# A change to a kernel

A Trainium2 kernel in raw Bass. Each change is traced through the code before it is run; then its result is given, and at the end why.

## The inputs

From the reference program:

~~~python
D_MODEL = 1024
BATCH = 1
SEQ = 512
DEPTH = 2
GRID_W = 64
CTX_LEN = 256
N_MIXERS = 2
N_MLA_LAYERS = (DEPTH + 1) // 2
N_GDN_LAYERS = DEPTH // 2
DEEPNORM_ALPHA = (2.0 * DEPTH) ** 0.25
DEEPNORM_BETA = (8.0 * DEPTH) ** -0.25
N_MOD = 6
LN_EPS = 1e-5
RMS_EPS = 1e-6
MLA_HEADS = D_MODEL // 128
MLA_Q_RANK = D_MODEL // 2
MLA_KV_RANK = D_MODEL // 4
MLA_NOPE = 128
MLA_ROPE = 64
MLA_V = 128
MLA_IN_W = MLA_Q_RANK + MLA_KV_RANK + MLA_ROPE
MLA_SCALE = (MLA_NOPE + MLA_ROPE) ** -0.5
Q_BLOCK = 128
ROPE_THETA = 10000.0
GDN_K_HEADS = D_MODEL // 128
GDN_V_HEADS = 2 * GDN_K_HEADS
GDN_DK = 128
GDN_DV = 128
GDN_KW = GDN_K_HEADS * GDN_DK
GDN_VW = GDN_V_HEADS * GDN_DV
GDN_QKV_W = 2 * GDN_KW + GDN_VW
GDN_IN_W = GDN_QKV_W + GDN_VW + 4 * GDN_V_HEADS
GDN_CONV = 5
CHUNK = 64
D_FF = int(math.ceil(8 * D_MODEL / 3 / 256)) * 256
N_MIXERS_2 = 3
EXPAND = 2
E_WIDTH = EXPAND * D_MODEL
HEAD_DIM = 128
N_Q_HEADS = E_WIDTH // HEAD_DIM
N_KV_HEADS = max(1, N_Q_HEADS // 4)
def setup_inputs(seed=0):
    out = dict(first_inputs(seed))
    for name, value in second_inputs(seed + 1).items():
        if name != "x":
            out[name + "_2"] = value
    return out
def setup_inputs(seed=0):
    import zlib
    import numpy as np
    out = dict(_drawn_inputs(seed))
    spreads = {}
    factors = {'ctx': 3.332,
     'b_mod': 6.288,
     'ln1_b': 4.061,
     'ln2_b': 3.774,
     'mla_q_norm': 8.0,
     'mla_kv_norm': 8.0,
     'gdn_norm': 8.0,
     'ctx_2': 8.0,
     'c_ctx_2': 5.061,
     'ada_b_2': 8.0,
     'attn_w_in_2': 2.947,
     'attn_sink_2': 8.0,
     's5_w_in_2': 4.284,
     's5_lam_re_2': 64.0,
     's5_lam_im_2': 64.0,
     's5_log_step_2': 64.0,
     's5_b_re_2': 64.0,
     's5_b_im_2': 64.0,
     's5_c_re_2': 64.0,
     's5_c_im_2': 64.0,
     's5_d_2': 4.739,
     's5_glu_w_2': 8.0,
     's5_glu_b_2': 64.0}
    for name, (base, spread) in spreads.items():
        noise = np.random.default_rng([zlib.crc32(name.encode()), seed]).standard_normal(out[name].shape)
        drawn = base * np.exp(spread * noise) if base else spread * noise
        out[name] = jnp.asarray(drawn.astype(out[name].dtype))
    for name, factor in factors.items():
        out[name] = (out[name] * factor).astype(out[name].dtype)
    return out
~~~

## The kernel

This version passes the check below. Parts that the changes do not touch are left out, as marked.

~~~python
import numpy as np
import concourse.bass as bass
from concourse import mybir
F32 = mybir.dt.float32
ACT = mybir.ActivationFunctionType
ALU = mybir.AluOpType
AX = mybir.AxisListType
D = 1024
LAT, CTX = 512, 256
T = LAT + CTX
KD = D // 128
GRID_W = 64
# ... lines 13 to 20 left out
LATS = ((0, 512),)
# ... lines 22 to 34 left out
PRODUCTS = [
    ("q_up", 4, 2), ("k_up", 2, 2), ("v_up", 2, 2), ("mla_out", 8, 2),
    ("ffn_in0", 8, 2), ("ffn_out0", KF, 1),
    ("gdn_q", 8, 2), ("gdn_kv", 8, 2), ("gdn_ba", 8, 1), ("gdn_z", 8, 2), ("gdn_out", 16, 1), ("ffn_in1", 8, 2), ("ffn_out1", KF, 1),
    ("att_qk", 8, 2), ("att_v", 8, 2), ("att_z", 8, 2), ("att_out", 16, 1),
    ("s5_in", 8, 2), ("s5_glu", 16, 1), ("s5_z", 8, 2), ("s5_out", 16, 1),
]
# ... lines 42 to 48 stand in the diff
        self.ring = f("ring", 2, SLOT)
        self.tmp = f("tmp", 2, 2, T)
        self.mod = f("mod", 144, 4)
        self.vec = f("vec", ins["vecs"].shape[1])
# ... lines 53 to 55 left out
        self.fold = f("fold", 2, KD, 2)
# ... lines 57 to 59 left out
        self.spill = nc.dram_tensor("spill", (128, KD * T), F32, kind="Internal").ap().rearrange("p (k t) -> p k t", k=KD)
        self.area_size = (nc.sbuf_bytes_remaining // 4) - 40
        self.area = f("area", self.area_size)
        self.P = nc.alloc_psum_tensor("P", [128, 4, 1024], F32)
        self.ring_ready = [self.sem(f"ring_ready{s}") for s in range(2)]
        self.mm_done = self.sem("mm_done")
        self.live = []
# ... lines 67 to 72 left out
    def sem(self, name):
        self.sems += 1
        got = self.nc.alloc_semaphore(f"{name}_{self.sems}")
        self.live.append(got)
# ... lines 77 to 83 stand in the diff
            self.spent = []
# ... lines 85 to 97 left out
    def prefetch(self, sp, name):
# ... lines 99 to 102 left out
        at = self.first[order[i]]
        for g in range(min(2, self.ins["w_" + order[i]].shape[0])):
            sp.wait_ge(self.mm_done, at + g - 1)
# ... lines 106 to 108 left out
def stream(c, sp, name, ahead=True, more=None, flat=False):
    at, groups = c.first[name], c.ins["w_" + name].shape[0]
    def body(g, s, first):
        if not first:
            sp.wait_ge(c.mm_done, g + (at - 1))
# ... lines 114 to 121 left out
    if ahead:
        c.prefetch(sp, name)
class GdnQueries:
# ... lines 125 to 130 stand in the diff
        for g in range(2, self.groups):
            sp.wait_ge(c.mm_done, self.at + g - 1)
# ... lines 133 to 136 left out
    def tensor(self, pe):
        c, at, (a, b) = self.c, self.at, LATS[0]
        for g in range(self.groups):
# ... lines 140 to 142 left out
            if g >= 2:
                pe.wait_ge(self.act_done, g - 1)
            if g == 0:
# ... lines 146 to 157 stand in the diff
        self.head.scalar(eng)
        for g in range(self.groups):
            eng.wait_ge(c.mm_done, g + (self.at + 1))
# ... lines 161 to 167 stand in the diff
                self.late(g - 1)
    def scalar_last(self, eng):
        eng.wait_ge(self.vec_done, self.groups)
        self.late(self.groups - 1)
# ... lines 172 to 178 stand in the diff
        for g in range(self.groups - 1):
            self.conv(dve, g)
    def vector_last(self, dve):
        self.conv(dve, self.groups - 1)
def dense(c, name, x, segs, act, vec=None, act_frees=True, pool=None, vector=None, mods=None, late=None, pe_first=None, settle=None, head=None, start=None):
    nc = c.nc
    kt, per = c.shape_of(name)
    at, groups = c.first[name], c.ins["w_" + name].shape[0]
    act_done, vec_done = c.sem(name + "_act_done"), c.sem(name + "_vec_done")
    freed = act_done if act_frees else vec_done
    c.vec_done = vec_done
    with c.block() as block:
        @block.sync
        def _(sp):
            if start:
                start(sp)
            def more(sp, g):
# ... lines 196 to 278 left out
    for part, to in enumerate((cos, sin)):
        sp.dma_start(to, c.ins[tabs[0]][:, LAT * part:LAT * part + LAT]).then_inc(landed, 16)
def dense_tokens(c, name, x, width, out, turn, rope=None):
    nc = c.nc
    kt, _ = c.shape_of(name)
    at, groups = c.first[name], c.ins["w_" + name].shape[0]
    copied, partner, turned, kept, done, laid = (
        c.sem(f"{name}_{n}") for n in ("copied", "partner", "turned", "kept", "turn_done", "laid"))
# ... lines 287 to 290 left out
    with c.block() as block:
# ... lines 292 to 346 left out
        def _(dve):
            dve.wait_ge(landed, 48)
            for n in range(blocks):
# ... lines 350 to 352 left out
                nc.vector.tensor_tensor(c.tmp[:, n % 2, 0, 0:LAT], spare[n % 2], sin, ALU.mult).then_inc(turned, 1)
                dve.wait_ge(turned, n + 1)
                dve.wait_ge(kept, n + 1)
                nc.vector.tensor_tensor(y[:, n, 0:LAT], y[:, n, 0:LAT], c.tmp[:, n % 2, 0, 0:LAT], ALU.add).then_inc(done, 1)
def split(x, n):
    return x.rearrange("p (b m) -> p b m", b=2)[:, :, 0:n]
def split_flat(x):
# ... lines 360 to 367 stand in the diff
    at, groups = c.first[name], c.ins["w_" + name].shape[0]
    plain = 1 if head else 0
    sem = lambda what: c.sem(f"{name}_{what}")
    act_done, vec_done = sem("act_done"), sem("vec_done")
    freed = act_done if act_frees else vec_done
    c.vec_done = vec_done
# ... lines 374 to 376 left out
    mixed, whole = sem("mixed"), sem("whole")
    t1, t2, t3, t4 = sums
    e1, e5, e7 = parts
    b11, b12, b21, b22 = (x[:, q * i:q * i + q, n * j:n * j + n] for i in range(2) for j in range(2))
    wide = lambda slot, i: c.ring[:, slot, 128 * q * i:128 * q * (i + 1)].rearrange("p (a b) -> p a b", a=2)
# ... lines 382 to 392 stand in the diff
            if ahead:
                ahead.sync(sp)
            if start:
                start(sp)
            def more(sp, g):
# ... lines 398 to 475 left out
        def _(eng):
# ... lines 477 to 483 left out
            def finish(g, s, first):
                if plain and first and s == 0:
                    eng.wait_ge(c.mm_done, at + 1)
                else:
                    eng.wait_ge(whole, g + (1 - plain))
                if vec and not first:
                    eng.wait_ge(vec_done, g - 1)
                if norm and g >= 2:
                    eng.wait_ge(norm.gathered, 2 * g - 3)
                last = None
                for j in range(2):
                    last = act(g, j, tile(s, j), c.tmp[:, s, j, :]) or last
                last.then_inc(act_done, 1)
                if late and not (first and s == 0):
                    eng.wait_ge(vec_done, g)
                    late(g - 1)
            def body(g, s, first):
# ... lines 501 to 510 left out
                eng.wait_ge(seven_p, g + (1 - plain))
# ... lines 512 to 528 left out
                norm.scalar_last(eng, 0)
            for g in range(groups):
# ... lines 531 to 537 stand in the diff
            if late:
                eng.wait_ge(vec_done, groups)
                late(groups - 1)
        @block.vector
        def _(dve):
# ... lines 543 to 548 left out
            def sums_of(g, s, first):
                slot = (at + s) % 2
                a11, a12, a21, a22 = (wide(slot, i) for i in range(4))
                fresh = first and s == plain
                dve.wait_ge(c.ring_ready[slot], landed(g, s))
                if not fresh:
                    dve.wait_ge(s_used, g - plain)
# ... lines 556 to 579 left out
            def finish(g, s, first):
                if not (plain and first and s == 0):
                    dve.wait_ge(c.mm_done, g + (at + 1))
                    tt(bank(s, 1, 0), bank(s, 1, 0), e1, ALU.add).then_inc(whole, 1)
                if vec:
                    dve.wait_ge(act_done, g + 1)
                    last = None
                    for j in range(2):
                        last = vec(g, j, tile(s, j), c.tmp[:, s, j, :]) or last
                    last.then_inc(vec_done, 1)
# ... lines 590 to 612 left out
            def last_group(g, s):
# ... lines 614 to 625 left out
                dve.wait_ge(c.mm_done, at + g + 1)
                norm.add(dve, k + 1, 0, bank(s, 1, 0))
                dve.wait_ge(vec_done, g)
# ... lines 629 to 644 left out
            if norm:
                if mods:
# ... lines 647 to 658 stand in the diff
    cols = 128 * q
    at, w = c.first[name], c.ins["w_" + name]
    groups = w.shape[0] // 2
    zero, odd = at % 2, (at + 1) % 2
    sem = lambda what: c.sem(f"{name}_{what}")
    act_done, vec_done = sem("act_done"), sem("vec_done")
    c.vec_done = vec_done
# ... lines 666 to 668 left out
    a11_in, a21_in, mixed, whole = (sem(f) for f in ("a11_in", "a21_in", "mixed", "whole"))
    t1, t2, t3, t4 = sums
    e1, e5, e7 = parts
    s1, s2, s4 = three
# ... lines 673 to 679 stand in the diff
        def _(sp):
            if start:
                start(sp)
            for g in range(groups):
                if g:
# ... lines 685 to 691 left out
                    sp.wait_ge(c.mm_done, at + 2 * g - 1)
# ... lines 693 to 708 left out
        def _(pe):
# ... lines 710 to 717 left out
            for g in range(groups):
                if g:
                    pe.wait_ge(a11_in, 16 * g)
                else:
# ... lines 722 to 727 stand in the diff
                    pe.wait_ge(t1_made, len(t1))
# ... lines 729 to 743 left out
                product(bank(g, 0, 0), a12, rows(b21), False).then_inc(c.mm_done, 1)
# ... lines 745 to 748 left out
                pe.sem_inc(c.mm_done, 1)
            if norm:
                pe.wait_ge(act_done, groups - 1)
                norm.sums(pe, (0, (2, 2)), (1, (3, 3)))
        @block.scalar
        def _(eng):
            copy = lambda o, i: nc.scalar.activation(o, i, ACT.Copy)
            def finish(g):
                eng.wait_ge(whole, g + 1)
                if vec and g >= 2:
                    eng.wait_ge(vec_done, g - 1)
# ... lines 760 to 769 stand in the diff
                if norm and g == 2:
                    if back:
                        eng.wait_ge(back, 16)
                    norm.prescale(eng, 2 * groups - 2)
                eng.wait_ge(one_p, g + 1)
                copy(e1, bank(g, 0, 0)).then_inc(one_k, 1)
# ... lines 776 to 799 left out
        def _(dve):
            tt = nc.vector.tensor_tensor
            def spread(runs, a, b, made, wait=None):
                k = 0
                for r in runs:
                    m = r.shape[1]
                    pick = lambda y: y[:, k:k + m, :] if not isinstance(y, list) else y[0][:, k:k + m, :]
                    tt(r, pick(a), pick(b), ALU.subtract).then_inc(made, 1)
                    k += m
# ... lines 809 to 815 stand in the diff
                    dve.wait_ge(a21_in, 16 * g)
                    dve.wait_ge(five_p, g)
# ... lines 818 to 826 stand in the diff
                    dve.wait_ge(c.ring_ready[zero], tile_in(0))
# ... lines 828 to 896 left out
            if mods:
                mods.finish(dve)
            if norm:
                last_group(groups - 1)
# ... lines 901 to 907 stand in the diff
        (self.squared, self.gathered, self.scaled, self.grown, self.squared_last, self.heaped, self.gathered_last, self.folded,
# ... lines 909 to 918 stand in the diff
    def part(self, hf):
# ... lines 920 to 923 left out
    def square(self, act, g):
        act.wait_ge(self.c.vec_done, g + 1)
        self.c.nc.scalar.activation(self.c.tmp[:, g % 2, :, 0:self.width], self.c.h[:, 2 * g:2 * g + 2, 0:self.width], ACT.Square
                                    ).then_inc(self.squared, 1)
    def gather(self, eng, tt, g):
        a, b = (self.c.tmp[:, g % 2, j, 0:self.width] for j in range(2))
        more = self.more[:, 0:self.width]
        eng.wait_ge(self.squared, g + 1)
        if g == 0:
            tt(more, a, b, ALU.add).then_inc(self.gathered, 1)
            return
        eng.wait_ge(self.gathered, 2 * g - 1)
        tt(more, more, a, ALU.add).then_inc(self.gathered, 1)
        eng.wait_ge(self.gathered, 2 * g)
        tt(more, more, b, ALU.add).then_inc(self.gathered, 1)
# ... lines 939 to 943 left out
        mods = lambda at: c.mod[:, at:at + KD, self.fold[0]:self.fold[0] + e]
        gain, shift = (c.vec[:, VEC_AT[x]:VEC_AT[x] + KD] for x in (self.gain, self.shift))
# ... lines 946 to 973 left out
        more = self.more[:, a:b]
# ... lines 975 to 1008 left out
        mean, square, root = (self.c.token[:, n, 0:self.tiles] for n in range(3))
# ... lines 1010 to 1023 left out
    def __init__(self, c, name, norm, gain, shift, parts, ctx=None, to=None):
        self.c, self.norm, self.width, self.gain, self.shift, self.parts, self.ctx = c, norm, norm.width, gain, shift, parts, ctx
        self.unit, self.arrive, self.got, self.settled = (c.sem(f"{name}_{n}") for n in ("unit", "arrive", "got_ctx", "settled"))
        self.to = c.h if to is None else to
# ... lines 1028 to 1035 left out
        h, V, norm = self.c.h, self.c.nc.vector, self.norm
# ... lines 1037 to 1058 left out
    def scalar(self, act):
        c = self.c
        if self.ctx is not None:
            act.wait_ge(self.got, 16)
        for k in range(KD):
            act.wait_ge(self.unit, k + 1)
            for e, (a, b) in enumerate(self.parts):
                last = c.nc.scalar.activation(c.u[:, k, a:b], c.h[:, k, a:b], ACT.Identity, scale=self.scale(e, k), bias=self.bias(e, k))
            if self.ctx is not None:
                scale, add = self.ctx
                last = c.nc.scalar.activation(c.u[:, k, LAT:T], c.h[:, k, LAT:T], ACT.Identity, scale=scale(k), bias=add(k))
            last.then_inc(self.arrive, 1)
def settle_norm(c, head, done=None):
# ... lines 1072 to 1094 left out
class Again:
    def __init__(self, c, name, scale, add):
        self.c, self.scale, self.add = c, scale, add
        self.arrive = c.sem(name + "_arrive")
    def scalar(self, act):
        c = self.c
        for k in range(KD):
            c.nc.scalar.activation(c.u[:, k, 0:LAT], c.h[:, k, 0:LAT], ACT.Identity, scale=self.scale(k), bias=self.add(k)
                                   ).then_inc(self.arrive, 1)
    def vector(self, dve):
        pass
def attention(c, name, rounds, per, window, q, k, v, out, at, scale, rope=None, sink=None, pool_work=None):
    nc = c.nc
    ahead, slots = 4, 5
# ... lines 1109 to 1129 left out
    width = lambda n: 128 * len(units[n][3])
# ... lines 1131 to 1136 left out
    with c.block() as block:
# ... lines 1138 to 1165 left out
                last.then_inc(sem["turned"], 1)
# ... lines 1167 to 1187 left out
                    act.wait_ge(sem["turned"], n - slots + 1)
# ... lines 1189 to 1191 left out
                act.wait_ge(sem["turned"], n + 1)
# ... lines 1193 to 1207 left out
        def _(dve):
# ... lines 1209 to 1231 left out
            def finish(n):
                dve.wait_ge(sem["prob"], n + 1)
                nc.vector.reciprocal(small[:, n % slots, 6:7], small[:, n % slots, 2:3]).then_inc(sem["inv"], 1)
# ... lines 1235 to 1247 left out
def gdn_scratch(c):
    dram = lambda name, *shape: c.nc.dram_tensor(name, shape, F32, kind="Internal").ap()
    c.gdn = {"nt": dram("gdn_nt", 16, 128, 1536), "at": dram("gdn_at", 8, 4, 128, 512), "kt": dram("gdn_kt", 8, 128, 768),
# ... lines 1251 to 1259 stand in the diff
        for t in range(6):
            for k in range(KD):
                last = c.nc.tensor.matmul(self.pba[:, t, :], c.u[:, k, 128 * t:128 * t + 128], c.ring[:, slot, 64 * k:64 * k + 64],
                                          start=k == 0, stop=k == KD - 1)
        last.then_inc(c.mm_done, 1)
    def keep(self, act):
        act.wait_ge(self.c.mm_done, self.first + 1)
        self.c.nc.scalar.activation(self.ba[:, :, :], self.pba, ACT.Copy)
def gdn_prepare(c, qkv, cols, at):
# ... lines 1269 to 1272 left out
    N = 6 * 32
    masks = qkv[:, 4:7, LAT:T]
    shift = qkv[:, 7, LAT:T]
# ... lines 1276 to 1281 left out
    rs = c.u[:, :, :].rearrange("p a b -> p (a b)")
    stat = c.stat[:, :, :].rearrange("p a b -> p (a b)")
    rsq = lambda i: rs[:, 1280 * (i % 4):1280 * (i % 4) + 1280]
    PF = c.P[:, :, :].rearrange("p a b -> p (a b)")
    sums = [PF[:, 1536 * n:1536 * n + T + LAT] for n in range(2)]
    pba, pg = PF[:, 3072:3072 + 384].rearrange("p (t n) -> p t n", t=6), PF[:, 3584:3584 + 4 * 96]
# ... lines 1288 to 1417 left out
def gdn_heads(c, qkv, cols, at, gain):
# ... lines 1419 to 1421 left out
    tmp = c.tmp[:, :, :, :].rearrange("p a b c -> p (a b c)")
    cut = lambda x, a, n: x[:, a:a + n]
# ... lines 1424 to 1441 left out
    NB = [cut(ring, 1024 * n, 1024)[0:96].rearrange("p (r c) -> p r c", r=32) for n in range(2)]
# ... lines 1443 to 1449 left out
    ms, rs = c.view(at + 3328, 8), c.view(at + 3336, 8)
# ... lines 1451 to 1454 left out
    PF = c.P[:, :, :].rearrange("p a b -> p (a b)")
    bank = lambda n, w=512, o=0: PF[:, 512 * n + o:512 * n + o + w]
# ... lines 1457 to 1476 left out
    chain, turned = sem("solve"), sem("solved")
    zeroed, h_back = sem("zeroed"), sem("h_back")
# ... lines 1479 to 1481 left out
    msq, mean, root, inv, unit, turn_o, kept_o, made = (
        sem(n) for n in ("msq", "mean", "root", "inv", "unit", "turn_o", "kept_o", "made"))
# ... lines 1484 to 2050 left out
    used = [0] * len(spaces)
# ... lines 2052 to 2124 left out
def s5_mixer(c):
    nc = c.nc
    NB, H, CH, CX = 16, 8, S5_CHUNKS, S5_CTX
    CL = CH - CX
    at = c.first["s5_in"]
# ... lines 2130 to 2133 left out
    rest = 2 * S5_HALF
# ... lines 2135 to 2145 left out
    NF = 14
    turn = [x for b in range(NB - NF) for x in (("y", b), ("k", NF + b))] + [("y", b) for b in range(NB - NF, NB)]
# ... lines 2148 to 2159 left out
    bank = lambda n: c.P[:, n // 2, 512 * (n % 2):512 * (n % 2) + 512]
# ... lines 2161 to 2163 left out
    parted, cleared, apart_used = S("parted"), S("cleared"), S("apart_used")
    spilled, const, skipped, in_kept, b_done, b_kept, chain, reloaded = (
        S(n) for n in ("spilled", "const", "skipped", "in_kept", "b_done", "b_kept", "chain", "reloaded"))
# ... lines 2167 to 2522 left out
CONDS = 34 * T
MOD_SLOT = 28160
# ... lines 2525 to 2551 left out
    before = [sum(len(mod_conds(m)) for m in range(lo, n)) for n in range(lo, hi + 1)]
# ... lines 2553 to 2558 left out
    def vector(eng):
        for n in range(lo, hi):
            i = n - lo
            eng.wait_ge(landed[i % len(slots)], 16 * (i // len(slots) + 1))
            for k, cc in enumerate(mod_conds(n)):
                if i or k:
                    eng.wait_ge(made, before[i] + k)
                mod_product(c, n, cc, slots[i % len(slots)], junk).then_inc(made, 1)
        mod_finish(c, eng, lo, hi, made, before[-1])
    return pool, vector
class ModStream:
    def __init__(self, c, name, lo, groups, fresh=None, hold=None, each=2):
        self.c, self.lo, self.groups, self.fresh, self.hold, self.each = c, lo, groups, fresh, hold, each
        self.landed = [c.sem(f"{name}_mod_landed{s}") for s in range(2)]
        self.made, self.ready = c.sem(name + "_mod_made"), c.sem(name + "_mod_ready")
        self.slots = [c.view(MOD_SLOT, D), c.stat[:, :, :].rearrange("p a b -> p (a b)")[:, 0:D]]
        self.count = 0
# ... lines 2576 to 2601 left out
    def finish(self, dve):
        mod_finish(self.c, dve, self.lo, self.lo + self.each * self.groups, self.made, self.count)
# ... lines 2604 to 2608 left out
VEC_AT = {}
# ... lines 2610 to 2614 left out
def opening(c, lat, k_rope):
# ... lines 2616 to 2620 left out
    conds = c.view(CONDS, 2, D)
    first_w = [c.view(D * n, D) for n in range(16)]
    junk = flat(c.stat[:, :, :])[:, 0:D]
    tmp = c.tmp[:, :, :, :].rearrange("p a b c -> p (a b c)")
    weights = [c.ring[:, n % 2, 1024 * (n // 2):1024 * (n // 2) + 1024] for n in range(4)] + [tmp[:, 1024 * n:1024 * n + 1024] for n in range(3)]
    sq = [c.stat[:, 0, :], c.stat[:, 1, :], c.view(MOD_SLOT, T), c.view(24832, T)]
    rs = [c.view(19 * T, T), c.view(20 * T, T)]
    base, eps = c.view(25600, 16), c.eps[:, 0:1]
    N, K = 128, S5_POW
# ... lines 2630 to 2640 left out
    turned = take(16, N)
# ... lines 2642 to 2708 left out
            def tile(n, segs=BOTH):
                pe.wait_ge(w_in[n], 16)
                pe.wait_ge(kept, n - 3)
                for a, b in segs:
                    for k in range(KD):
                        last = mmul(c.P[:, n - 4, a:b], weights[n][:, 128 * k:128 * k + 128], u[:, k, a:b], start=k == 0, stop=k == KD - 1)
                if segs[-1][1] == T:
                    last.then_inc(mm, 1)
# ... lines 2717 to 2888 left out
def program(nc, ins, out):
    c = Core(nc, ins)
    P = c.P
    act_fn, vec_fn = nc.scalar.activation, nc.vector
    h, u, area = c.h, c.u, c.view
    vcol = lambda name: (lambda k: c.vec[:, VEC_AT[name] + k:VEC_AT[name] + k + 1])
# ... lines 2895 to 2901 stand in the diff
        def act(g, j, ps, tmp):
            if sums and len(conds) == 1:
                return act_fn(split_tile(tmp[:, 0:LAT].unsqueeze(1)), split(ps, LAT // 2), ACT.Copy,
                              scale=c.mod[:, bass.ds(g * per + (j + gate), 1), conds[0]:conds[0] + 1].rearrange("p a b -> p (a b)"))
            if sums:
                for cc, (a, b), at_ in ((conds[0], (0, 384), 0), (conds[0], (384, LAT), 512), (conds[1], (LAT, T), 640)):
                    last = act_fn(tmp[:, a:b], ps[:, at_:at_ + b - a], ACT.Copy,
                                  scale=c.mod[:, bass.ds(g * per + (j + gate), 1), cc:cc + 1].rearrange("p a b -> p (a b)"))
                return last
            for cc, (a, b) in zip(conds, ((0, LAT), (LAT, T))):
                last = act_fn(tmp[:, a:b], ps[:, a:b], ACT.Copy, scale=c.mod[:, bass.ds(g * per + (j + gate), 1), cc:cc + 1].rearrange("p a b -> p (a b)"))
            return last
        def vec(g, j, ps, tmp):
            w = T if len(conds) > 1 else LAT
            hk, heap = h[:, one(g * per + j), 0:w], c.heap[:, 0:w].unsqueeze(1)
            if back and isinstance(g, int) and g + j == 0:
                vec_fn.wait_ge(h_back, 16)
            vec_fn.scalar_tensor_tensor(out=hk, in0=hk, scalar=ALPHA, in1=tmp[:, 0:w].unsqueeze(1), op0=ALU.mult, op1=ALU.add
                                        ).then_inc(mixed, 1)
            vec_fn.wait_ge(mixed, g * per + (j + 1))
            if isinstance(g, int) and g + j == 0:
                last = vec_fn.tensor_copy(heap, hk)
            else:
                if j:
                    vec_fn.wait_ge(heaped, g + 1)
                else:
                    vec_fn.wait_ge(c.vec_done, g)
                last = vec_fn.tensor_tensor(heap, heap, hk, ALU.add)
            if j < per - 1:
                last.then_inc(heaped, 1)
# ... lines 2932 to 2938 stand in the diff
        w = T if len(conds) > 1 else LAT
        def act(g, j, ps, tmp):
            return act_fn(tmp[:, 0:w], ps[:, 0:w], ACT.Silu if j == 0 else ACT.Copy)
        def vec(g, j, ps, tmp):
            if j == 0:
                return None
            other = c.tmp[:, g_slot[0], 0, 0:w]
            return vec_fn.tensor_tensor(hidden[:, one(g), 0:w], other.unsqueeze(1), tmp[:, 0:w].unsqueeze(1), ALU.mult)
# ... lines 2947 to 2958 left out
        def product_split(g, j, ps, tmp):
# ... lines 2960 to 2962 left out
            if spill and g == KF - KD:
                vec_fn.wait_ge(spill[1], 16)
            return vec_fn.tensor_tensor(split_tile(hidden[:, one(g), 0:w]), split_tile(pairs_first[0][:, 0:w].unsqueeze(1)),
# ... lines 2966 to 2974 stand in the diff
        return [area(at + n * i, n) for i in range(3)]
    def cut(x, at, q, n):
        return x[:, at:at + q * n].rearrange("p (k t) -> p k t", t=n)
    flat_u = u.rearrange("p k t -> p (k t)")
    def three_in_u(q):
        return [flat_u[:, T + 128 * q * n:T + 128 * q * (n + 1)] for n in range(3)]
    def parts_in_stat(n):
        return [flat_stat[:, n * i:n * i + n] for i in range(3)]
# ... lines 2983 to 2986 left out
        def vec(g, j, ps, tmp):
            d = dst[:, one(g * 2 + j), 0:2 * n]
            return vec_fn.tensor_tensor(d, d, tmp[:, 0:2 * n].unsqueeze(1), ALU.mult)
# ... lines 2990 to 2994 left out
        def vec(g, j, ps, tmp):
            d = dst[:, one(g * 2 + j), 0:w]
            return vec_fn.tensor_tensor(d, d, tmp[:, 0:w].unsqueeze(1), ALU.mult)
# ... lines 2998 to 3003 left out
    early = mod_stage(c, "q_up", 16, 36, mod_slots, flat_stat[:, 0:D])
    dense(c, "q_up", lat, BOTH, lambda g, j, ps, tmp: act_fn(q_all[:, one(g * 2 + (j + 1)), :], ps[:, 0:T].unsqueeze(1), ACT.Copy),
          pool=early[0], vector=early[1], settle=lambda sp: sp.wait_ge(c.s5_stored, 48))
    late = mod_stage(c, "k_up", 36, 42, mod_slots, flat_stat[:, 0:D])
# ... lines 3008 to 3022 left out
    norm = Norm(c, "ln1_0", T, 16, (0, 1), u[:, 7, :], "ln1_g0", "ln1_b0", 24, (0, 1))
# ... lines 3024 to 3027 left out
    def make_norm(*which, **more):
        def make():
            c.clear_sems()
            norms[:] = [Norm(c, *which, **more)]
            norms[0].ctx_in = c.sem("ctx_in")
            return norms[0]
        return make
    aside = hidden[:, KF - KD:KF, :]
    head = Head(c, "ln1_0", norm, vcol("ln1_g0"), vcol("ln1_b0"), BOTH, to=aside)
    spilled = c.sem("ffn_in0_spilled")
    flat_h = h.rearrange("p k t -> p (k t)")
    sums = [flat_h[:, 1536 * n:1536 * n + 1536].rearrange("p (k t) -> p k t", k=4) for n in range(3)]
    three = [flat_h[:, 4608 + 512 * n:5120 + 512 * n].rearrange("p (a b) -> p a b", a=2) for n in range(3)]
    def put_aside(sp):
        sp.wait_ge(head.settled, 1)
        sp.dma_start(c.spill, aside).then_inc(spilled, 16)
    feed_forward(0, (0, 1), BOTH, hidden,
                 (lambda pool: s5_tables(c, pool, [area(KF * T, 7840)], 3, 8), None),
                 mods=ModStream(c, "ffn_in0", 50, KF, each=1), head=head,
                 sums=([sums[0], sums[1], u[:, 0:4, T // 2:T], sums[2]], three),
# ... lines 3048 to 3054 stand in the diff
    at = 32 * T
    cols = area(at, 8, 6, 6, 2, 2) if False else None
    cols_flat = area(at, 1152)
# ... lines 3058 to 3061 left out
    def convolved(first, segs):
        w = segs[-1][1]
        tapped = c.sem(f"gdn_tapped{first}")
        def raw_rows(g, j, ps, tmp):
# ... lines 3066 to 3068 left out
        def short_conv(g, j, ps, tmp):
# ... lines 3070 to 3084 left out
        def silu(g):
# ... lines 3086 to 3088 left out
    raw_rows, short_conv, silu = convolved(0, LATS)
    spilled = c.sem("gdn_q_spilled")
    def put_aside(sp):
        sp.wait_ge(head.settled, 1)
        sp.dma_start(c.spill[:, :, 0:LAT], h[:, :, 0:LAT]).then_inc(spilled, 16)
    queries = GdnQueries(c, u, raw_rows, short_conv, silu, head, put_aside)
# ... lines 3095 to 3101 stand in the diff
    gdn_prepare(c, qkv, cols, at)
    gdn_heads(c, qkv, cols, at, c.vec[:, VEC_AT["gdn_norm"]:VEC_AT["gdn_norm"] + 1])
    c.clear_sems()
# ... lines 3105 to 3121 stand in the diff
    head.got = norm.ctx_in
    qk = area(0, 20, T)
    v2 = area(20 * T, 6, 512)
# ... lines 3125 to 3136 left out
    attention(c, "att", 4, 4, True,
# ... lines 3138 to 3140 left out
              out=lambda i, j, t: qk[:, i * 4 + j, 128 * t:128 * t + 128],
              at=24 * T, scale=ATT_SCALE,
# ... lines 3143 to 3152 stand in the diff
    p, y5 = area(0, 16, LAT), area(S5_HALF, 16, LAT)
    def glu_act(g, j, ps, tmp):
        at = VEC_AT["s5_glu_b"] + 2 * g + j
# ... lines 3156 to 3158 left out
    dense_big(c, "s5_glu", p, LAT // 2, glu_act, [[area(20480 + 2048 * n, 8, 256)] for n in range(4)], parts_in_stat(LAT // 2),
# ... lines 3160 to 3169 stand in the diff
    b = w.reshape(k // 128, 128, n // (per * width), per, width)
    return np.ascontiguousarray(b.transpose(2, 1, 3, 0, 4)).reshape(n // (per * width), 128, -1)
# ... lines 3172 to 3179 left out
    for name, width, half in (("mla", 64, 16), ("att", 128, 32)):
# ... lines 3181 to 3196 left out
    before, after, open_ = np.where(b >= a, 0, -1e30), np.where(b <= a, 0, -1e30), np.zeros((128, 128))
# ... lines 3198 to 3243 left out
    vec = {"sink": np.broadcast_to(x["attn_sink_2"][0], (128, 16)), "c": columns(x["c"][0]), "c_ctx": columns(x["c_ctx"]),
           "c_2": columns(x["c_2"][0]), "c_ctx_2": columns(x["c_ctx_2"]), "mla_q_norm": columns(x["mla_q_norm"][0]),
           "mla_kv_norm": columns(x["mla_kv_norm"][0]), "gdn_norm": columns(x["gdn_norm"][0]), "s5_d": columns(x["s5_d_2"][0]),
           "s5_glu_b": columns(x["s5_glu_b_2"][0])}
# ... lines 3248 to 3265 left out
~~~

## The check

Each version is built for the chip and then run in the instruction-level simulator with its race detector on. The run must end, and the outputs must be finite and agree with the reference within bounds. A version can fail by a data race, a semaphore race, a deadlock, NaN or inf, wrong values, a read of memory that it has not written, or a refusal by the build. The simulator fills memory that was never written with NaN and refuses most reads of bytes that still belong to an earlier tile. The race detector takes semaphore waits and drains, with what follows from them, as order. Queue order serves between TensorE's matmuls and transposes, except in the row-tile case below; on another engine it does not order a compute instruction's write after an earlier compute instruction's read, whatever the distance. It also counts as data races, when nothing orders them, two engines on one PSUM bank and 32-partition quadrant, reads included; two matmuls from different row tiles of one tiling mode into one bank and quadrant; and two Pool instructions in which different Q7 cores both read or both write the same 16 partitions, the cores being counted from each operand's start partition. A wait on an engine's compute instruction covers its earlier compute instructions. Most reads of SBUF or PSUM bytes last written under another tensor's name are refused, padding included.

## Change 1, to the kernel above

~~~diff
--- before.py
+++ after.py
@@ -42,7 +42,7 @@
 class Core:
     def __init__(self, nc, ins):
         self.nc, self.ins = nc, ins
-        self.sems, self.live, self.spent = 0, [], []
+        self.sems, self.live, self.spent, self.rest = 0, [], [], None
         f = lambda name, *shape: nc.alloc_sbuf_tensor(name, [128, *shape], F32)
         self.hu = f("hu", 2, KD, T)
         self.h, self.u = self.hu[:, 0], self.hu[:, 1]
@@ -77,7 +77,8 @@
         return got
     def clear_sems(self):
         assert not self.spent
-        self.spent, self.live = self.live, []
+        used = self.rest.signals() if self.rest else []
+        self.spent, self.live = [x for x in self.live if not any(x is y for y in used)], used
     def block(self):
         if self.spent:
             self.nc.clear_and_free_semaphores(self.spent)
@@ -125,6 +126,7 @@
     def __init__(self, c, x, act, vec, late, head, aside):
         self.c, self.x, self.act, self.vec, self.late, self.head, self.aside = c, x, act, vec, late, head, aside
         self.at, self.groups = c.first["gdn_q"], 4
+        self.turned = 1 - head.norm.turn
         self.act_done, self.vec_done = c.sem("gdn_q_act_done"), c.sem("gdn_q_vec_done")
     def sync(self, sp):
         c = self.c
@@ -146,12 +148,12 @@
                 for k in range(KD):
                     pe.wait_ge(self.head.arrive, k + 1)
                     for j in range(2):
-                        last = c.nc.tensor.matmul(c.P[:, 2 + j, a:b], w(j, k), self.x[:, k, a:b], start=k == 0, stop=k == KD - 1,
+                        last = c.nc.tensor.matmul(c.P[:, 2 * self.turned + j, a:b], w(j, k), self.x[:, k, a:b], start=k == 0, stop=k == KD - 1,
                                                   skip_group_check=True)
             else:
                 for j in range(2):
                     for k in range(KD):
-                        last = c.nc.tensor.matmul(c.P[:, 2 - 2 * (g % 2) + j, a:b], w(j, k), self.x[:, k, a:b], start=k == 0, stop=k == KD - 1)
+                        last = c.nc.tensor.matmul(c.P[:, 2 * ((g + self.turned) % 2) + j, a:b], w(j, k), self.x[:, k, a:b], start=k == 0, stop=k == KD - 1)
             last.then_inc(c.mm_done, 1)
     def scalar(self, eng):
         c = self.c
@@ -161,7 +163,7 @@
             if g >= 2:
                 eng.wait_ge(self.vec_done, g - 1)
             for j in range(2):
-                last = self.act(g, j, c.P[:, 2 - 2 * (g % 2) + j, :], c.tmp[:, g % 2, j, :])
+                last = self.act(g, j, c.P[:, 2 * ((g + self.turned) % 2) + j, :], c.tmp[:, g % 2, j, :])
             last.then_inc(self.act_done, 1)
             if g:
                 eng.wait_ge(self.vec_done, g)
@@ -172,7 +174,7 @@
     def conv(self, dve, g):
         dve.wait_ge(self.act_done, g + 1)
         for j in range(2):
-            last = self.vec(g, j, self.c.P[:, 2 - 2 * (g % 2) + j, :], self.c.tmp[:, g % 2, j, :])
+            last = self.vec(g, j, self.c.P[:, 2 * ((g + self.turned) % 2) + j, :], self.c.tmp[:, g % 2, j, :])
         last.then_inc(self.vec_done, 1)
     def vector(self, dve):
         self.head.vector(dve)
@@ -360,8 +362,31 @@
     return x.rearrange("p (b m) -> p b m", b=2)
 def split_tile(x):
     return x.rearrange("p o (b m) -> p (o b) m", b=2)
+class Rest:
+    def __init__(self, c, act, vec, tile, corner, e1, groups, plain, at, whole, act_done, vec_done, freed):
+        self.c, self.act, self.vec, self.tile, self.corner, self.e1 = c, act, vec, tile, corner, e1
+        self.groups, self.plain, self.at = groups, plain, at
+        self.whole, self.act_done, self.vec_done, self.freed = whole, act_done, vec_done, freed
+    def signals(self):
+        return [self.whole, self.act_done, self.vec_done]
+    def mix(self, dve):
+        dve.wait_ge(self.c.mm_done, self.at + self.groups)
+        self.c.nc.vector.tensor_tensor(self.corner, self.corner, self.e1, ALU.add).then_inc(self.whole, 1)
+    def scalar(self, eng):
+        g, s, last = self.groups - 1, (self.groups - 1) % 2, None
+        eng.wait_ge(self.whole, self.groups - self.plain)
+        for j in range(2):
+            last = self.act(g, j, self.tile(s, j), self.c.tmp[:, s, j, :]) or last
+        last.then_inc(self.act_done, 1)
+    def vector(self, dve):
+        g, s, last = self.groups - 1, (self.groups - 1) % 2, None
+        dve.wait_ge(self.act_done, self.groups)
+        for j in range(2):
+            last = self.vec(g, j, self.tile(s, j), self.c.tmp[:, s, j, :]) or last
+        last.then_inc(self.vec_done, 1)
+        dve.wait_ge(self.vec_done, self.groups)
 def dense_seven(c, name, x, n, act, sums, parts, vec=None, act_frees=True, pool=None, mods=None, late=None, head=None,
-                ready=None, start=None, settle=None, three=None, over=False, after=None, ahead=None, norm=None):
+                ready=None, start=None, settle=None, three=None, over=False, after=None, ahead=None, norm=None, defer=False):
     nc = c.nc
     kt, _ = c.shape_of(name)
     q = kt // 2
@@ -382,11 +407,14 @@
     s1, s2, s4 = three or (c.ring[:, 0, 2048:2560].rearrange("p (a b) -> p a b", a=2),
                            c.ring[:, 1, 2048:2560].rearrange("p (a b) -> p a b", a=2), c.ring[:, :, 2560:2816])
     col = lambda a, k: a[:, k // 2, 128 * (k % 2):128 * (k % 2) + 128]
-    turned = 1 if ahead or isinstance(head, Head) else 0
+    source = ahead.head if ahead else head if isinstance(head, Head) else None
+    turned = 1 - source.norm.turn if source else 0
     eight_p = sem("p8") if norm else None
     tile = lambda s, j: c.P[:, 2 * (s ^ turned) + j, :]
     bank = lambda s, j, h: tile(s, j)[:, 512 * h:512 * h + n]
     landed = lambda g, s: (g - s) * 8 + 16 * ((at + s) // 2 + 1)
+    if defer:
+        c.rest = Rest(c, act, vec, tile, bank((groups - 1) % 2, 1, 0), e1, groups, plain, at, whole, act_done, vec_done, freed)
     with c.block() as block:
         @block.sync
         def _(sp):
@@ -531,7 +559,7 @@
                 body(g, g % 2, g < 2)
             if norm:
                 last_group()
-            else:
+            elif not defer:
                 finish(groups - 1, (groups - 1) % 2, groups <= 2)
             if after:
                 after.keep(eng)
@@ -647,12 +675,13 @@
                     mods.finish(dve)
                 last_group(groups - 1, (groups - 1) % 2)
             else:
-                finish(groups - 1, (groups - 1) % 2, groups <= 2)
+                if not defer:
+                    finish(groups - 1, (groups - 1) % 2, groups <= 2)
                 if mods:
                     mods.finish(dve)
 def tiles_of(runs):
     return [r[:, i, :] for r in runs for i in range(r.shape[1])]
-def dense_big(c, name, x, n, act, sums, parts, three, vec=None, pool=None, mods=None, ready=None, start=None, norm=None, back=None):
+def dense_big(c, name, x, n, act, sums, parts, three, vec=None, pool=None, mods=None, ready=None, start=None, norm=None, back=None, rest=None, turn=0):
     nc = c.nc
     kt, _ = c.shape_of(name)
     q = kt // 2
@@ -673,7 +702,7 @@
     b11, b12, b21, b22 = (x[:, q * i:q * i + q, n * j:n * j + n] for i in range(2) for j in range(2))
     a11, a12 = c.ring[:, zero, 0:cols], c.ring[:, zero, cols:2 * cols]
     a21, a22 = c.ring[:, odd, 0:cols], c.ring[:, odd, cols:2 * cols]
-    bank = lambda g, j, h: c.P[:, 2 * (g % 2) + j, 512 * h:512 * h + n]
+    bank = lambda g, j, h: c.P[:, 2 * ((g + turn) % 2) + j, 512 * h:512 * h + n]
     tile_in = lambda t: 16 * ((at + t) // 2 + 1)
     with c.block() as block:
         @block.sync
@@ -722,6 +751,8 @@
                     pe.wait_ge(c.ring_ready[zero], tile_in(0))
                 if g >= 2:
                     pe.wait_ge(act_done, g - 1)
+                elif g and rest:
+                    pe.wait_ge(rest.freed, rest.groups)
                 product(bank(g, 0, 0), a11, rows(b11), True).then_inc(one_p, 1)
                 pe.wait_ge(s_made, 4 * g + 1)
                 if g == 0:
@@ -760,10 +791,12 @@
                 if norm and g >= 2:
                     eng.wait_ge(norm.gathered, 2 * g - 3)
                 for j in range(2):
-                    last = act(g, j, c.P[:, 2 * (g % 2) + j, :], c.tmp[:, g % 2, j, :])
+                    last = act(g, j, c.P[:, 2 * ((g + turn) % 2) + j, :], c.tmp[:, g % 2, j, :])
                 last.then_inc(act_done, 1)
             if mods:
                 mods.conditions(eng)
+            if rest:
+                rest.scalar(eng)
             for g in range(groups):
                 if g:
                     finish(g - 1)
@@ -809,7 +842,7 @@
             def finish(g):
                 dve.wait_ge(act_done, g + 1)
                 for j in range(2):
-                    last = vec(g, j, c.P[:, 2 * (g % 2) + j, :], c.tmp[:, g % 2, j, :])
+                    last = vec(g, j, c.P[:, 2 * ((g + turn) % 2) + j, :], c.tmp[:, g % 2, j, :])
                 last.then_inc(vec_done, 1)
             for g in range(groups):
                 if g:
@@ -818,9 +851,13 @@
                 elif ready:
                     ready(dve)
                 if g == 0:
+                    if rest:
+                        rest.mix(dve)
                     spread(t1, b12, b11, t1_made)
                 dve.wait_ge(c.ring_ready[odd], tile_in(2 * g + 1))
                 tt(s1, a21, a22, ALU.add).then_inc(s_made, 1)
+                if g == 0 and rest:
+                    rest.vector(dve)
                 if g == 0:
                     dve.wait_ge(t1_made, len(t1))
                     spread(t3, b22, b12, t3_made)
@@ -901,7 +938,8 @@
             else:
                 finish(groups - 1)
 class Norm:
-    def __init__(self, c, name, width, gate, conds, more, gain=None, shift=None, base=None, fold=(), pooled=True):
+    def __init__(self, c, name, width, gate, conds, more, gain=None, shift=None, base=None, fold=(), pooled=True, turn=0):
+        self.turn = turn
         self.c, self.width, self.n, self.gate, self.conds, self.more = c, width, width // 2, gate, conds, more
         self.gain, self.shift, self.base, self.fold, self.pooled = gain, shift, base, fold, pooled
         self.tiles = width // 128
@@ -909,10 +947,10 @@
          self.meaned, self.summed, self.moment, self.rooted, self.spread, self.mean_kept, self.centred, self.pooled_out) = (
             c.sem(f"{name}_{n}") for n in ("squared", "gathered", "scaled", "grown", "squared_last", "heaped", "gathered_last", "folded",
                                            "meaned", "summed", "moment", "rooted", "spread", "mean_kept", "centred", "pool_centred"))
-        self.mean = split(c.P[:, 0, :], self.n)
-        self.rs = c.P[:, 1, :].rearrange("p (b m) -> p b m", b=2)[:, :, 64:64 + self.n]
+        self.mean = split(c.P[:, 2 * turn, :], self.n)
+        self.rs = c.P[:, 2 * turn + 1, :].rearrange("p (b m) -> p b m", b=2)[:, :, 64:64 + self.n]
         self.kept = split_flat(c.stat[:, 0, 0:width])
-        self.token_mean, self.token_square = c.P[:, 1, 0:self.tiles], c.P[:, 1, 8:8 + self.tiles]
+        self.token_mean, self.token_square = c.P[:, 2 * turn + 1, 0:self.tiles], c.P[:, 2 * turn + 1, 8:8 + self.tiles]
         self.by_pool = (3, 5, 7)
     def row(self, k):
         return split_flat(self.c.h[:, k, 0:self.width])
@@ -1251,9 +1289,9 @@
              "nb": dram("gdn_nb", 8, 2, 2, 6, 4, 1024), "xa": dram("gdn_xa", 8, 2, 2, 6, 4, 1024),
              "xb": dram("gdn_xb", 8, 2, 2, 6, 4, 1024)}
 class Gates:
-    def __init__(self, c, at):
+    def __init__(self, c, at, turned):
         self.c, self.ba, self.first = c, c.view(at, 6, 64), c.first["gdn_ba"]
-        self.pba = c.P[:, 2, 0:384].rearrange("p (t n) -> p t n", t=6)
+        self.pba = c.P[:, 2 * turned, 0:384].rearrange("p (t n) -> p t n", t=6)
     def products(self, pe):
         c, slot = self.c, self.first % 2
         pe.wait_ge(c.ring_ready[slot], 16 * (self.first // 2 + 1))
@@ -2895,7 +2933,7 @@
     flat_stat = c.stat[:, :, :].rearrange("p a b -> p (a b)")
     def modcol(base, cond_):
         return lambda k: c.mod[:, base + k, cond_:cond_ + 1]
-    def residual(name, x, gate, conds, segs, pool=None, mods=None, back=None, sums=None, parts=None, three=None, norm=None, begin=None):
+    def residual(name, x, gate, conds, segs, pool=None, mods=None, back=None, sums=None, parts=None, three=None, norm=None, begin=None, rest=None, turn=0):
         per = 2 if three else c.shape_of(name)[1]
         mixed, heaped = c.sem(name + "_mixed"), c.sem(name + "_heaped")
         h_back = c.sem(name + "_h_back")
@@ -2932,7 +2970,8 @@
             return last
         if three:
             dense_big(c, name, x, segs[-1][1] // 2, act, sums, parts, three, vec, pool=pool, mods=mods, start=begin or back and (lambda sp: back(sp, h_back)),
-                      norm=norm, back=back and h_back)
+                      norm=norm, back=back and h_back, rest=rest, turn=turn)
+            c.rest = None
         else:
             dense_seven(c, name, x, T // 2, act, sums, parts, vec, mods=mods, norm=norm)
     def feed_forward(layer, conds, segs, hidden, pools=(None, None), mods=None, head=None, sums=None, spill=None, outs=None, norm=None, early=None):
@@ -2966,9 +3005,9 @@
                                         split(ps, n), ALU.mult)
         parts = [c.tmp[:, 0, 1, 0:n], c.tmp[:, 1, 1, 0:n], c.tmp[:, 0, 1, n:2 * n]]
         dense_seven(c, f"ffn_in{layer}", u, n, gate_split, sums[0], parts, product_split, act_frees=False, pool=pools[0], mods=mods,
-                    head=head, three=sums[1], over=layer == 0, settle=spill and spill[0])
+                    head=head, three=sums[1], over=layer == 0, settle=spill and spill[0], defer=True)
         residual(f"ffn_out{layer}", hidden, layer * 48 + 40, conds, segs, pool=pools[1], back=spill and spill[2], sums=outs and outs[0],
-                 parts=parts_in_stat(w // 2), three=outs and outs[1], norm=norm and norm(), begin=early)
+                 parts=parts_in_stat(w // 2), three=outs and outs[1], norm=norm and norm(), begin=early, rest=c.rest, turn=1)
     def sums_at(at, q, n):
         return [area(at + q * n * i, q, n) for i in range(4)]
     def parts_at(at, n):
@@ -3048,7 +3087,7 @@
                  spill=(put_aside, spilled, lambda sp, back: sp.dma_start(h, c.spill).then_inc(back, 16)),
                  outs=([[area(KF * T, 11, 384)], [area(KF * T + 4224, 11, 384)], [hidden[:, 0:11, 384:768]],
                         [area(KF * T + 8448, 10, 384), cut(flat_u, T + 4224, 1, 384)]], three_in_u(11)),
-                 norm=make_norm("ln2_0", T, 40, (0, 1), u[:, 7, :], "ln2_g0", "ln2_b0", 48, (0, 1)))
+                 norm=make_norm("ln2_0", T, 40, (0, 1), u[:, 7, :], "ln2_g0", "ln2_b0", 48, (0, 1), turn=1))
     norm = norms[0]
     head = Head(c, "ln2_0", norm, vcol("ln2_g0"), vcol("ln2_b0"), BOTH)
     qkv = area(0, 32, T)
@@ -3095,7 +3134,7 @@
     raw_rows, short_conv, silu = convolved(8, BOTH)
     flat_h = h.rearrange("p k t -> p (k t)")
     sums = [flat_h[:, 1536 * n:1536 * n + 1536].rearrange("p (k t) -> p k t", k=4) for n in range(4)]
-    dense_seven(c, "gdn_kv", u, T // 2, raw_rows, sums, parts_at(34 * T, T // 2), short_conv, late=silu, after=Gates(c, at),
+    dense_seven(c, "gdn_kv", u, T // 2, raw_rows, sums, parts_at(34 * T, T // 2), short_conv, late=silu, after=Gates(c, at, queries.turned),
                 ahead=queries, ready=lambda eng: eng.wait_ge(spilled, 16))
     gdn_scratch(c)
     c.clear_sems()
@@ -3105,17 +3144,17 @@
     o_gdn = qkv[:, 16:32, :]
     act, vec = silu_split(o_gdn, LAT // 2)
     dense_seven(c, "gdn_z", u, LAT // 2, act, sums_at(0, 4, LAT // 2), parts_at(6 * T, LAT // 2), vec,
-                mods=ModStream(c, "gdn_z", 72, 8, fresh=0), head=Again(c, "gdn_z", modcol(56, 0), modcol(48, 0)))
+                mods=ModStream(c, "gdn_z", 72, 8, fresh=0), head=Again(c, "gdn_z", modcol(56, 0), modcol(48, 0)), defer=True)
     norm = Norm(c, "ln1_1", LAT, 64, (0,), u[:, 7, :], "ln1_g1", "ln1_b1", 72, (0,))
     residual("gdn_out", o_gdn, 48 + 16, (0,), LATS, mods=ModStream(c, "gdn_out", 88, 4), parts=parts_at(12 * T, LAT // 2),
-             sums=[[area(2048 * n, 8, 256)] for n in range(4)], three=three_in_u(8), norm=norm)
+             sums=[[area(2048 * n, 8, 256)] for n in range(4)], three=three_in_u(8), norm=norm, rest=c.rest)
     head = Head(c, "ln1_1", norm, vcol("ln1_g1"), vcol("ln1_b1"), LATS)
     feed_forward(1, (0,), LATS, hidden, (None, lambda pool: s5_tables(c, pool, [area(KF * T, 7840)], 8, 10)),
                  mods=ModStream(c, "ffn_in1", 96, KF, fresh=1, hold=head.unit), head=head,
                  sums=([hidden[:, 4 * n:4 * n + 4, LAT:T] for n in range(4)], [hidden[:, 16 + 2 * n:18 + 2 * n, LAT:T] for n in range(3)]),
                  outs=([[hidden[:, 0:11, LAT:T]], [hidden[:, 11:22, LAT:T]], [hidden[:, 0:11, 256:512]],
                         [cut(flat_u, T + 4224, 4, 256), area(24800, 5, 256), cut(flat_stat, T, 2, 256)]], three_in_u(11)),
-                 norm=make_norm("ln2_1", LAT, 88, (0,), area(MOD_SLOT, LAT), "ln2_g1", "ln2_b1", 96, (2,), pooled=False),
+                 norm=make_norm("ln2_1", LAT, 88, (0,), area(MOD_SLOT, LAT), "ln2_g1", "ln2_b1", 96, (2,), pooled=False, turn=1),
                  early=lambda sp: sp.dma_start(h[:, :, LAT:T], ins["ctx_2"].rearrange("p (k t) -> p k t", k=KD)).then_inc(norms[0].ctx_in, 16))
     norm = norms[0]
     head = Head(c, "ln2_1", norm, vcol("ln2_g1"), vcol("ln2_b1"), LATS, (modcol(104, 3), modcol(96, 3)))
@@ -3143,10 +3182,10 @@
               sink=c.vec[:, VEC_AT["sink"]:VEC_AT["sink"] + 16],
               pool_work=lambda pool: s5_tables(c, pool, [area(21120, 7840)], 13, 16))
     act, vec = silu_split(qk, T // 2)
-    dense_seven(c, "att_z", u, T // 2, act, sums_at(27 * T, 4, T // 2), parts_at(35 * T, T // 2), vec)
+    dense_seven(c, "att_z", u, T // 2, act, sums_at(27 * T, 4, T // 2), parts_at(35 * T, T // 2), vec, defer=True)
     norm = Norm(c, "ln_2_0", T, 112, (2, 3), area(18432, T), "ln_g_20", "ln_b_20", 120, (2, 3))
     residual("att_out", qk, 96 + 16, (2, 3), BOTH, parts=parts_in_stat(T // 2), three=three_in_u(8),
-             sums=[[area(20160, 8, 384)], [area(23232, 8, 384)], [qk[:, 0:8, 384:768]], [cut(flat_u, T + 3072, 6, 384), area(26304, 2, 384)]], norm=norm)
+             sums=[[area(20160, 8, 384)], [area(23232, 8, 384)], [qk[:, 0:8, 384:768]], [cut(flat_u, T + 3072, 6, 384), area(26304, 2, 384)]], norm=norm, rest=c.rest)
     settle_norm(c, Head(c, "ln_2_0", norm, vcol("ln_g_20"), vcol("ln_b_20"), BOTH))
     c.clear_sems()
     reloaded = s5_mixer(c)
@@ -3160,10 +3199,10 @@
               [area(8192 + 1024 * n, 1024) for n in range(3)], glu_vec)
     act, vec = silu_split(y5, LAT // 2)
     dense_seven(c, "s5_z", u, LAT // 2, act, sums_at(0, 4, LAT // 2), parts_at(4096, LAT // 2), vec,
-                ready=lambda eng: eng.wait_ge(reloaded, 32))
+                ready=lambda eng: eng.wait_ge(reloaded, 32), defer=True)
     norm = Norm(c, "ln_2_1", LAT, 136, (2,), u[:, 7, :])
     residual("s5_out", y5, 120 + 16, (2,), LATS, parts=parts_in_stat(LAT // 2), three=three_in_u(8),
-             sums=[[area(20480 + 2048 * n, 8, 256)] for n in range(4)], norm=norm)
+             sums=[[area(20480 + 2048 * n, 8, 256)] for n in range(4)], norm=norm, rest=c.rest)
     settle_norm(c, Last(c, "ln_2_1", norm, vcol("ln_g_21"), vcol("ln_b_21"), LATS), (out.rearrange("p (k t) -> p k t", k=KD), c.sem("stored")))
 def blocks(w, per, width=128):
     k, n = w.shape
~~~

### Trace

1. The hunks, in the diff's order.
 - `Core.__init__` adds `self.rest = None`; `clear_sems` keeps `rest.signals()` live.
 - `GdnQueries`: `turned = 1 - head.norm.turn` picks the PSUM pairs.
 - New `Rest`: the last group's corner add, ACT pass and DVE pass; semaphores `whole`, `act_done`, `vec_done`.
 - `dense_seven`: `defer`, `turned` from the norm, last `finish` skipped on ACT and DVE.
 - `dense_big`: `rest`, `turn`; banks `2 * ((g + turn) % 2) + j`; calls to `mix`, `scalar`, `vector`; one PE wait.
 - `Norm`: `turn` moves `mean`, `rs` and the token sums by two tiles of `P`.
 - `Gates`: `pba` in `P[:, 2 * turned]`.
 - `residual`, `feed_forward` and the callers: ffn_in0/1, gdn_z, att_z, s5_z defer; the two ffn_out use `turn=1`.

2. Does a clear hit a semaphore that `Rest` still needs? In `feed_forward`, `dense_seven` sets `c.rest`; then `norm()` runs `clear_sems` while the arguments of `residual` are evaluated. `used` is the three signals, so `spent` leaves them out and `live` starts with them. `freed` is one of the three. `mm_done` is created before `self.live = []`, so it is never cleared. `c.rest = None` follows `dense_big`, and the next `clear_sems` retires the three. gdn_z, att_z and s5_z have no clear before their residual. Closed.

3. The counts, for ffn_in0. D_FF is 2816, KF = 22, groups = 22, plain = 1. Without its last `finish` the block leaves `act_done` = `vec_done` = 21 and `whole` = 20. `mix` waits `mm_done >= at + 22`, the old `g + (at + 1)` with g = 21, and raises `whole` to 21. `scalar` waits `groups - plain` = 21 and makes `act_done` 22; `vector` waits 22 and makes `vec_done` 22. For att_z, with 8 groups and plain 0: `whole` 7 to 8, then 8 and 8. Each threshold is reached once.

4. PSUM pairs. ffn_in0 has a Head whose norm has turn 0, so turned = 1; s = 21 % 2 = 1 gives `2 * (1 ^ 1)` = P0/P1 for the remainder. ffn_out0 with turn 1 puts group 0 in P2/P3, so the PE does not meet `mix` or `scalar` there. Group 1 goes to P0/P1 behind `pe.wait_ge(rest.freed, rest.groups)`; `freed` is `vec_done` there, because `product_split` reads `ps`. For gdn_z (`Again`), att_z and s5_z turned is 0, the remainder is in P2/P3 and group 0 in P0/P1; `freed` is `act_done`, and their vec reads only SBUF. DVE `mix` and the ACT read of the pair are ordered by `whole`, and the ACT and DVE reads by `act_done`. ACT's next PSUM read is `bank(0, 0, 0)`, the other pair. Clean.

5. The norm's move. In ffn_out0 group 2 uses `2 * (3 % 2)` = P2/P3 and group 3 uses P0/P1. `norm.sums` follows `act_done >= groups - 1` = 3, so group 2 is evacuated, and with turn 1 it writes P2/P3. The two turns match.
 Next, `queries.turned` = 0: gdn_q groups 0..3 take P0, P2, P0, P2 while the norm sits in P2/P3. Group 0 waits `head.arrive` up to 8 before PE reaches group 1, so the norm has been used, as in the mirrored old layout. gdn_kv takes turned = 0: its s = 0 is P0/P1, opposite gdn_q's last pair. Gates goes to P0; kv has 24 tiles, 12 groups, last s = 1, hence P2/P3. All consistent.

6. The ln2_1 norm also has turn 1, and its consumer's call (att_qk, lines 3125 to 3136) is left out. Does group 0 there land on P2/P3? If it goes through `dense_seven` with this Head, turned = 0 and group 0 is in P0/P1. The call and the bank mapping in `dense` are not printed, so this stays an open risk.

7. Is unfinished data of x read early? Group 0's first product reads `rows(b11)`, rows 0..10 for ffn_out, 0..7 for the others; t1 reads b12 and b11, the same rows. The deferred write is row 21, or rows 14 and 15, inside b21/b22. `rest.vector` ends with `dve.wait_ge(self.vec_done, self.groups)` before `spread(t3, ...)` and before any later `s_made`. The PE product `a12, rows(b21)` is the one that increments `mm_done`, printed after the `s_made` and `t1_made` waits; the waits in 729 to 742 are not printed. Reading s2, s4 or t3 there needs a later DVE increment, which covers `rest.vector`.

8. Does anything overwrite e1 before `mix` reads it? gdn_z's e1 is area 4608..4864, inside gdn_out's t3 (4096..6144). `mix` precedes t3 on DVE, but queue order alone would not order that write after the read. `rest.vector` waits `act_done`, which follows ACT's wait on `whole`, which `mix` raises; that closes it. t1 is 0..2048, away from e1. att_z's e1 is 26880..27264; att_out's t1 and t2 end at 26304, and only the later t4 reaches 27072. s5_z's e1 at 4096 is outside 20480 and up. The ffn e1 is `c.tmp[:, 0, 1, 0:n]`, written next by ACT's `finish(0)`, behind `whole >= 1` of ffn_out, after `mix`.

9. tmp slot 1 is filled by `rest.scalar` and read by `rest.vector`. ACT's `finish(1)` waits the new `whole >= 2`, a DVE increment after `rest.vector`'s completion wait. The dropped `vec_done, g - 1` wait of the old ACT finish guarded a read in the previous block. The old `dense_big` began by reading x on PE and DVE with no wait on that block's vec, so the block boundary must order it; its body is not printed.

10. Captured state. `product_split` waits `spill[1]` only at g = 14, inside the first block, so no cleared semaphore is waited on. `pairs_first` is used for j = 1, after j = 0 of the same loop. `back` reloads h, where ffn_in0 kept three of its four sums and `three`; PE's products are over by then, and `Rest` touches only tmp, PSUM and hidden.

11. Cycle? `mix` waits products already issued; ACT waits `mix`; `rest.vector` waits ACT; PE group 1 waits either. `mix`, `rest.scalar` and `rest.vector` wait only for those products and for each other, so nothing waits back on PE. No loop.

12. No fault was found in the printed lines. The riskiest new access is PE's group 1 write into the deferred pair, closed by `pe.wait_ge(rest.freed, rest.groups)`; next is t3 over gdn_z's e1, closed by the `whole` to `act_done` chain. The residual doubt is the unprinted att_qk call and any fixed tile in unprinted norm lines. The forecast is a pass.

Verdict before the run: it passes the check (chance of passing: 82 in 100).

### Result

The version passed the check. It also gave the right result on a Trainium2 chip.

## Why change 1 passed

A near version failed with a semaphore race:

~~~text
SemaphoreRace: DVE (I-5597) increments semaphore 126:ffn_in0_whole_167 from 0 to 1 but is not ordered after Pool (I-5072), which cleared it: on hardware the increment may land before that and be discarded.
~~~

From that version to this one:

~~~diff
--- before.py
+++ after.py
@@ -43,5 +43,5 @@
     def __init__(self, nc, ins):
         self.nc, self.ins = nc, ins
-        self.sems, self.live, self.spent = 0, [], []
+        self.sems, self.live, self.spent, self.rest = 0, [], [], None
         f = lambda name, *shape: nc.alloc_sbuf_tensor(name, [128, *shape], F32)
         self.hu = f("hu", 2, KD, T)
@@ -78,5 +78,6 @@
     def clear_sems(self):
         assert not self.spent
-        self.spent, self.live = self.live, []
+        used = self.rest.signals() if self.rest else []
+        self.spent, self.live = [x for x in self.live if not any(x is y for y in used)], used
     def block(self):
         if self.spent:
@@ -367,4 +368,6 @@
         self.groups, self.plain, self.at = groups, plain, at
         self.whole, self.act_done, self.vec_done, self.freed = whole, act_done, vec_done, freed
+    def signals(self):
+        return [self.whole, self.act_done, self.vec_done]
     def mix(self, dve):
         dve.wait_ge(self.c.mm_done, self.at + self.groups)
@@ -2969,4 +2972,5 @@
             dense_big(c, name, x, segs[-1][1] // 2, act, sums, parts, three, vec, pool=pool, mods=mods, start=begin or back and (lambda sp: back(sp, h_back)),
                       norm=norm, back=back and h_back, rest=rest, turn=turn)
+            c.rest = None
         else:
             dense_seven(c, name, x, T // 2, act, sums, parts, vec, mods=mods, norm=norm)
~~~

The easiest place to break was the lifetime of the three semaphores that `Rest` carries from one block into the next. In `feed_forward`, `dense_seven(..., defer=True)` leaves the last group's increments of `whole`, `act_done` and `vec_done` to `residual`. Between the two, `norm and norm()` runs `make`, which calls `c.clear_sems()`, and the next `c.block()` clears whatever is in `spent`.

This version keeps them out: `used = self.rest.signals() if self.rest else []`, then `spent` takes only the names not in `used`, and `live` starts with `used`. `c.rest = None` after `dense_big` lets a later `clear_sems` retire them.

The near version has `self.spent, self.live = self.live, []`. Its message names `ffn_in0_whole`: Pool cleared it, and a DVE increment takes it from 0 to 1 with no order after the clear. That increment is likely the one in `mix`, `.then_inc(self.whole, 1)`, the only DVE increment of `whole` deferred past the clear; a count restarting at 0 fits. The rule, an increment that follows a clear must be ordered after it, comes from the message. By the code, ACT's wait for `groups - plain` = 21 could then not be met either; not run.

The trace in hindsight. The forecast was right. Step 2 decided it: it followed `clear_sems` being called while the arguments of `residual` are evaluated, and closed it with `used`, the line the near version lacks. Step 3's counts recompute: 21, 21 and 20 before the remainder, then 22, 22 and 21 for ffn_in0.

Step 8 holds: queue order alone would not order the t3 write after the read of e1, and `rest.vector` does wait `act_done`, which follows `whole`.

Steps 6, 7 and 9 rested on left-out lines: the att_qk call, the waits before the `a12` product, and the body of `block`. The pass settles these doubts for the simulator, and the chip run gave the right result.

To carry over. When a change carries a block's last increments into a later block, check every clear that runs between, including one called inside an argument, and that it spares each semaphore still to be incremented or waited on.
